# Attention phase: rescheduling the previous tile's output-projection and norm stages among the current tile's heads on the tensor, scalar and vector engines

A Trainium2 kernel in raw Bass, reviewed for correctness before it was run.

## The reference

~~~python
import jax, jax.numpy as jnp
from jax import lax
import numpy as np
D_MODEL = 1024
BATCH = 1
SEQ = 128
DEPTH = 1
DEC_BATCH = 1
DEC_SEQ = 1024
PAST_LEN = 128
F32 = jnp.float32
GRID_W = 64
EPS = 1e-6
NEG = -1e30
M_HEADS = 4
M_WIDTH = D_MODEL // 2
M_DH = M_WIDTH // M_HEADS
M_CHUNK = 64
A_HEADS = 8
A_KV = 2
A_REP = A_HEADS // A_KV
A_DH = (D_MODEL // 2) // A_HEADS
WINDOW = 128
BLOCK = 128
ROPE_BASE = 10000.0
IN_SIZES = (M_WIDTH, M_WIDTH, M_WIDTH, M_WIDTH, 4 * M_HEADS, A_HEADS * A_DH, A_KV * A_DH, A_KV * A_DH)
IN_COLS = 4 * M_WIDTH + 4 * M_HEADS + (A_HEADS + 2 * A_KV) * A_DH
N_KEYS = 128
N_EXPERTS = N_KEYS * N_KEYS
P_HEADS = 8
P_DKEY = 256
P_HALF = P_DKEY // 2
P_TOPK = 16
P_TOKBLK = 128
kernel_name = 'hybrid_mlstm_swa_peer_diffusion_step'
def rmsnorm(x, g):
    xf = x.astype(F32)
    y = xf * lax.rsqrt(jnp.mean(xf * xf, axis=-1, keepdims=True) + EPS)
    return (y * g.astype(F32)).astype(x.dtype)
def modulate(h, shift, scale):
    return h * (1 + scale[:, None, :]) + shift[:, None, :]
def split_cols(z):
    outs, off = [], 0
    for s in IN_SIZES:
        outs.append(z[..., off:off + s])
        off += s
    return outs
def rope_2d(x):
    T = x.shape[1]
    rows = T // GRID_W
    row = jnp.repeat(jnp.arange(rows, dtype=F32), GRID_W)
    col = jnp.tile(jnp.arange(GRID_W, dtype=F32), rows)
    half = A_DH // 2
    quarter = half // 2
    inv = ROPE_BASE ** (-jnp.arange(quarter, dtype=F32) / quarter)
    xf = x.astype(F32)
    def rot(xa, pos):
        ang = pos[:, None] * inv[None, :]
        cos = jnp.cos(ang)[None, :, None, :]
        sin = jnp.sin(ang)[None, :, None, :]
        x1, x2 = xa[..., :quarter], xa[..., quarter:]
        return jnp.concatenate([x1 * cos - x2 * sin, x1 * sin + x2 * cos], axis=-1)
    return jnp.concatenate([rot(xf[..., :half], row), rot(xf[..., half:], col)], axis=-1).astype(x.dtype)
def mlstm_chunkwise(q, k, v, li, lf, C0, n0, m0):
    B, T, H, dh = q.shape
    nc = T // M_CHUNK
    def chunks(a):
        return jnp.moveaxis(a.reshape((B, nc, M_CHUNK) + a.shape[2:]), 1, 0)
    lower = jnp.tril(jnp.ones((M_CHUNK, M_CHUNK), dtype=bool))
    def step(carry, inp):
        C, n, m = carry
        qc, kc, vc, lic, lfc = inp
        b = jnp.swapaxes(jnp.cumsum(lfc, axis=1), 1, 2)
        ig = jnp.swapaxes(lic, 1, 2)
        a_inter = b + m[..., None]
        d = jnp.where(lower, b[..., :, None] - b[..., None, :] + ig[..., None, :], -jnp.inf)
        m_t = jnp.maximum(a_inter, jnp.max(d, axis=-1))
        w_inter = jnp.exp(a_inter - m_t)
        s = jnp.einsum('blhd,bshd->bhls', qc, kc) * jnp.exp(d - m_t[..., None])
        num = (jnp.einsum('bhls,bshv->blhv', s, vc)
               + jnp.swapaxes(w_inter, 1, 2)[..., None] * jnp.einsum('blhk,bhkv->blhv', qc, C))
        den = jnp.sum(s, axis=-1) + w_inter * jnp.einsum('blhk,bhk->bhl', qc, n)
        den = jnp.maximum(jnp.abs(den), jnp.exp(-m_t))
        h = num / jnp.swapaxes(den, 1, 2)[..., None]
        m_new = m_t[..., -1]
        g = jnp.exp(b[..., -1:] - b + ig - m_new[..., None])
        decay = jnp.exp(b[..., -1] + m - m_new)
        C_new = decay[..., None, None] * C + jnp.einsum('bhs,bshk,bshv->bhkv', g, kc, vc)
        n_new = decay[..., None] * n + jnp.einsum('bhs,bshk->bhk', g, kc)
        return (C_new, n_new, m_new), h
    (C, n, m), hs = lax.scan(step, (C0, n0, m0), tuple(chunks(a) for a in (q, k, v, li, lf)))
    return jnp.moveaxis(hs, 0, 1).reshape(B, T, H, dh), (C, n, m)
def mlstm_mixer(mq, mk, mv, mo, gt, b_gates, mh_g, st_f, st_b):
    B, T, _ = mq.shape
    def heads(a):
        return a.astype(F32).reshape(B, T, M_HEADS, M_DH)
    q = heads(mq) * (M_DH ** -0.5)
    k = heads(mk)
    v = heads(mv)
    g = (gt.astype(F32) + b_gates.astype(F32)).reshape(B, T, 4, M_HEADS)
    li_f, lf_f = g[:, :, 0], jax.nn.log_sigmoid(g[:, :, 1])
    li_b, lf_b = g[:, :, 2], jax.nn.log_sigmoid(g[:, :, 3])
    h_f, fin_f = mlstm_chunkwise(q, k, v, li_f, lf_f, *st_f)
    def rev(a):
        return jnp.flip(a, axis=1)
    h_b, fin_b = mlstm_chunkwise(rev(q), rev(k), rev(v), rev(li_b), rev(lf_b), *st_b)
    h = h_f + rev(h_b)
    h = h * lax.rsqrt(jnp.mean(h * h, axis=-1, keepdims=True) + EPS) * mh_g.astype(F32).reshape(M_HEADS, M_DH)
    out = jax.nn.sigmoid(mo.astype(F32)) * h.reshape(B, T, M_WIDTH)
    return out.astype(mq.dtype), fin_f, fin_b
def sink_attend(s, sink, vals):
    sk = sink.astype(F32).reshape(1, A_KV, A_REP, 1, 1)
    mx = jnp.maximum(jnp.max(s, axis=-1, keepdims=True), sk)
    p = jnp.exp(s - mx)
    den = jnp.sum(p, axis=-1, keepdims=True) + jnp.exp(sk - mx)
    return jnp.einsum('bgrqk,bkgd->bqgrd', p / den, vals.astype(F32))
def attn_context(q, k, v, sink):
    B, S = q.shape[:2]
    nb = S // BLOCK
    scale = A_DH ** -0.5
    qb = jnp.moveaxis(q.astype(F32).reshape(B, nb, BLOCK, A_KV, A_REP, A_DH), 1, 0)
    kf = k.astype(F32)
    def one(qblk):
        s = jnp.einsum('bqgrd,bkgd->bgrqk', qblk, kf) * scale
        return sink_attend(s, sink, v)
    out = lax.map(one, qb)
    return jnp.moveaxis(out, 0, 1).reshape(B, S, A_HEADS * A_DH)
def attn_latent(q, k, v, kc, vc, sink):
    B, T = q.shape[:2]
    nb = T // BLOCK
    scale = A_DH ** -0.5
    qb = jnp.moveaxis(q.astype(F32).reshape(B, nb, BLOCK, A_KV, A_REP, A_DH), 1, 0)
    pad = ((0, 0), (BLOCK, BLOCK), (0, 0), (0, 0))
    def windows(a):
        ap = jnp.pad(a.astype(F32), pad).reshape(B, nb + 2, BLOCK, A_KV, A_DH)
        w = jnp.concatenate([ap[:, :-2], ap[:, 1:-1], ap[:, 2:]], axis=2)
        return jnp.moveaxis(w, 1, 0)
    kw, vw = windows(k), windows(v)
    qpos = jnp.arange(nb)[:, None] * BLOCK + jnp.arange(BLOCK)[None, :]
    kpos = jnp.arange(nb)[:, None] * BLOCK - BLOCK + jnp.arange(3 * BLOCK)[None, :]
    mask = ((kpos[:, None, :] >= 0) & (kpos[:, None, :] < T)
            & (jnp.abs(kpos[:, None, :] - qpos[:, :, None]) <= WINDOW))
    kcf, vcf = kc.astype(F32), vc.astype(F32)
    def one(args):
        qblk, kblk, vblk, mblk = args
        s_c = jnp.einsum('bqgrd,bkgd->bgrqk', qblk, kcf) * scale
        s_w = jnp.where(mblk, jnp.einsum('bqgrd,bkgd->bgrqk', qblk, kblk) * scale, NEG)
        s = jnp.concatenate([s_c, s_w], axis=-1)
        vals = jnp.concatenate([vcf, vblk], axis=1)
        return sink_attend(s, sink, vals)
    out = lax.map(one, (qb, kw, vw, mask))
    return jnp.moveaxis(out, 0, 1).reshape(B, T, A_HEADS * A_DH)
def peer(h, w_q, sub_a, sub_b, u_tab, v_tab):
    B, T, D = h.shape
    N = B * T
    x = h.reshape(N, D)
    q = (x @ w_q).astype(F32).reshape(N, P_HEADS, P_DKEY)
    sa = jnp.einsum('nhd,kd->nhk', q[..., :P_HALF], sub_a.astype(F32))
    sb = jnp.einsum('nhd,kd->nhk', q[..., P_HALF:], sub_b.astype(F32))
    va, ia = lax.top_k(sa, P_TOPK)
    vb, ib = lax.top_k(sb, P_TOPK)
    cand = (va[..., :, None] + vb[..., None, :]).reshape(N, P_HEADS, P_TOPK * P_TOPK)
    cidx = (ia[..., :, None] * N_KEYS + ib[..., None, :]).reshape(N, P_HEADS, P_TOPK * P_TOPK)
    top, pos = lax.top_k(cand, P_TOPK)
    eidx = jnp.take_along_axis(cidx, pos, axis=-1)
    gates = jax.nn.softmax(top, axis=-1).astype(h.dtype)
    nblk = N // P_TOKBLK
    def blk(args):
        xb, eb, gb = args
        a = jax.nn.gelu(jnp.einsum('pd,phkd->phk', xb, u_tab[eb]))
        return jnp.einsum('phk,phkd->pd', gb * a, v_tab[eb])
    out = lax.map(blk, (x.reshape(nblk, P_TOKBLK, D),
                        eidx.reshape(nblk, P_TOKBLK, P_HEADS, P_TOPK),
                        gates.reshape(nblk, P_TOKBLK, P_HEADS, P_TOPK)))
    return out.reshape(B, T, D).astype(h.dtype)
def trunk_layer(x, cvec, prm, ctx_cache):
    (w_ada, b_ada, n1, n2, w_in, b_g, mh_g, qg, kg, sink, w_out, pwq, psa, psb, pu, pv) = prm
    B, T, _ = x.shape
    sh1, sc1, g1, sh2, sc2, g2 = jnp.split(jax.nn.silu(cvec) @ w_ada + b_ada, 6, axis=-1)
    h = modulate(rmsnorm(x, n1), sh1, sc1)
    mq, mk, mv, mo, gt, aq, ak, av = split_cols(h @ w_in)
    q = rmsnorm(aq.reshape(B, T, A_HEADS, A_DH), qg)
    k = rmsnorm(ak.reshape(B, T, A_KV, A_DH), kg)
    v = av.reshape(B, T, A_KV, A_DH)
    if ctx_cache is None:
        zero = (jnp.zeros((B, M_HEADS, M_DH, M_DH), F32), jnp.zeros((B, M_HEADS, M_DH), F32),
                jnp.full((B, M_HEADS), NEG, F32))
        m_out, fin_f, fin_b = mlstm_mixer(mq, mk, mv, mo, gt, b_g, mh_g, zero, zero)
        a_out = attn_context(q, k, v, sink)
        new = (k, v, jnp.stack([fin_f[0], fin_b[0]], axis=1), jnp.stack([fin_f[1], fin_b[1]], axis=1),
               jnp.stack([fin_f[2], fin_b[2]], axis=1))
    else:
        kc, vc, C0, n0, m0 = ctx_cache
        C0, n0, m0 = C0.astype(F32), n0.astype(F32), m0.astype(F32)
        m_out, _, _ = mlstm_mixer(mq, mk, mv, mo, gt, b_g, mh_g,
                                  (C0[:, 0], n0[:, 0], m0[:, 0]), (C0[:, 1], n0[:, 1], m0[:, 1]))
        a_out = attn_latent(rope_2d(q), rope_2d(k), v, kc, vc, sink)
        new = None
    mix = jnp.concatenate([m_out, a_out.astype(x.dtype)], axis=-1) @ w_out
    x = x + g1[:, None, :] * mix
    h2 = modulate(rmsnorm(x, n2), sh2, sc2)
    x = x + g2[:, None, :] * peer(h2, pwq, psa, psb, pu, pv)
    return x, new
def setup_inputs(seed: int = 0) -> dict:
    key = jax.random.key(seed)
    ks = jax.random.split(key, 28)
    def nrm(k, shape, s=1.0):
        return (s * jax.random.normal(k, shape)).astype(F32)
    gate_base = jnp.tile(jnp.repeat(jnp.array([0.0, 3.0], F32), M_HEADS), 2)
    return {
        'x_prompt': nrm(ks[0], (BATCH, SEQ, D_MODEL)),
        'x_sample': nrm(ks[1], (DEC_BATCH, DEC_SEQ, D_MODEL)),
        'c': nrm(ks[2], (DEC_BATCH, D_MODEL)),
        'cache_attn_k': nrm(ks[3], (DEC_BATCH, DEPTH, PAST_LEN, A_KV, A_DH)),
        'cache_attn_v': nrm(ks[4], (DEC_BATCH, DEPTH, PAST_LEN, A_KV, A_DH)),
        'state_mlstm_C': nrm(ks[5], (DEC_BATCH, DEPTH, 2, M_HEADS, M_DH, M_DH)),
        'state_mlstm_n': nrm(ks[6], (DEC_BATCH, DEPTH, 2, M_HEADS, M_DH)),
        'state_mlstm_m': nrm(ks[7], (DEC_BATCH, DEPTH, 2, M_HEADS)),
        'c_ctx': nrm(ks[8], (D_MODEL,)),
        'w_ada': nrm(ks[9], (DEPTH, D_MODEL, 6 * D_MODEL), D_MODEL ** -0.5),
        'b_ada': nrm(ks[10], (DEPTH, 6 * D_MODEL), 0.01),
        'norm1_g': 1.0 + nrm(ks[11], (DEPTH, D_MODEL), 0.05),
        'norm2_g': 1.0 + nrm(ks[12], (DEPTH, D_MODEL), 0.05),
        'w_in': nrm(ks[13], (DEPTH, D_MODEL, IN_COLS), D_MODEL ** -0.5),
        'b_gates': gate_base + nrm(ks[14], (DEPTH, 4 * M_HEADS), 0.5),
        'mh_norm_g': 1.0 + nrm(ks[15], (DEPTH, M_WIDTH), 0.05),
        'q_norm_g': 1.0 + nrm(ks[16], (DEPTH, A_DH), 0.05),
        'k_norm_g': 1.0 + nrm(ks[17], (DEPTH, A_DH), 0.05),
        'sink_logits': nrm(ks[18], (DEPTH, A_HEADS)),
        'w_out': nrm(ks[19], (DEPTH, D_MODEL, D_MODEL), D_MODEL ** -0.5),
        'peer_w_q': nrm(ks[20], (DEPTH, D_MODEL, P_HEADS * P_DKEY), D_MODEL ** -0.5),
        'peer_sub_a': nrm(ks[21], (DEPTH, N_KEYS, P_HALF), P_HALF ** -0.5),
        'peer_sub_b': nrm(ks[22], (DEPTH, N_KEYS, P_HALF), P_HALF ** -0.5),
        'peer_u': nrm(ks[23], (DEPTH, N_EXPERTS, D_MODEL), D_MODEL ** -0.5),
        'peer_v': nrm(ks[24], (DEPTH, N_EXPERTS, D_MODEL), P_HEADS ** -0.5),
    }
def reference(x_prompt, x_sample, c, cache_attn_k, cache_attn_v, state_mlstm_C, state_mlstm_n,
              state_mlstm_m, c_ctx, w_ada, b_ada, norm1_g, norm2_g, w_in, b_gates, mh_norm_g,
              q_norm_g, k_norm_g, sink_logits, w_out, peer_w_q, peer_sub_a, peer_sub_b, peer_u, peer_v):
    def layer_params(l):
        return (w_ada[l], b_ada[l], norm1_g[l], norm2_g[l], w_in[l], b_gates[l], mh_norm_g[l],
                q_norm_g[l], k_norm_g[l], sink_logits[l], w_out[l], peer_w_q[l], peer_sub_a[l],
                peer_sub_b[l], peer_u[l], peer_v[l])
    xp = x_prompt
    cp = jnp.broadcast_to(c_ctx, (xp.shape[0], D_MODEL))
    ks_, vs_, Cs, ns, ms = [], [], [], [], []
    for l in range(DEPTH):
        xp, (k_l, v_l, C_l, n_l, m_l) = trunk_layer(xp, cp, layer_params(l), None)
        ks_.append(k_l)
        vs_.append(v_l)
        Cs.append(C_l)
        ns.append(n_l)
        ms.append(m_l)
    xs = x_sample
    for l in range(DEPTH):
        xs, _ = trunk_layer(xs, c, layer_params(l),
                            (cache_attn_k[:, l], cache_attn_v[:, l], state_mlstm_C[:, l],
                             state_mlstm_n[:, l], state_mlstm_m[:, l]))
    return (xp, xs, jnp.stack(ks_, axis=1), jnp.stack(vs_, axis=1), jnp.stack(Cs, axis=1),
            jnp.stack(ns, axis=1), jnp.stack(ms, axis=1))
_drawn_inputs = setup_inputs
def setup_inputs(seed=0):
    import zlib
    import numpy as np
    out = dict(_drawn_inputs(seed))
    spreads = {}
    factors = {'state_mlstm_C': 5.638,
     'state_mlstm_n': 8.0,
     'state_mlstm_m': 8.0,
     'mh_norm_g': 3.198,
     'q_norm_g': 7.988,
     'sink_logits': 44.354}
    for name, (base, spread) in spreads.items():
        noise = np.random.default_rng([zlib.crc32(name.encode()), seed]).standard_normal(out[name].shape)
        drawn = base * np.exp(spread * noise) if base else spread * noise
        out[name] = __import__('jax').numpy.asarray(drawn.astype(out[name].dtype))
    for name, factor in factors.items():
        out[name] = (out[name] * factor).astype(out[name].dtype)
    return out
~~~

## The kernel before

This version passed the check below.

Parts that the change does not touch are left out, as marked.

~~~python
from contextlib import ExitStack
from itertools import chain, repeat
import numpy as np
import concourse.bass as bass
from concourse import mybir
ALU = mybir.AluOpType
ACT = mybir.ActivationFunctionType
AX = mybir.AxisListType
F32 = mybir.dt.float32
U32 = mybir.dt.uint32
P = 128
D = 1024
KD = D // P
TILES = 9
COND = 2
MH, MW = 4, 512
AH, AKV, ADH = 8, 2, 64
QKH = AH + AKV
PH, TOPK = 8, 16
SLOTS = PH * TOPK
GROUP = 8
NSIDE = 2 * PH
ADA = 6 * D
IN_COLS = 4 * MW + QKH * ADH + AKV * ADH + 4 * MH
C_Q, C_K, C_V, C_O, C_A, C_R = (i * 512 for i in range(6))
REST = IN_COLS - C_R
EPS = 1e-6
NEG = -1e30
# ... lines 29 to 31 left out
class Count:
    def __init__(self, eng, sem, per=0, t=0, tick=None):
        self.eng, self.sem, self.base, self.k, self.tick = eng, sem, t * per, 0, tick
    def link(self, ins):
        self.k += 1
        ins.then_inc(self.sem, 1)
        self.eng.wait_ge(self.sem, self.base + self.k)
        if self.tick is not None:
            self.eng.sem_inc(self.tick, 1)
def conditioning(nc, g, io):
    CH = 512
    NCH = ADA // CH
    RING = 3
    with ExitStack() as ctx:
        def sb(name, shape, dt=F32):
            return ctx.enter_context(nc.sbuf_tensor(name, shape, dt))
        def sem(name):
            return ctx.enter_context(nc.semaphore(name))
# ... lines 50 to 58 left out
        acc = [ctx.enter_context(nc.psum_tensor(f"ada_acc{j}", [P, CH], F32)) for j in range(RING)]
        colT = ctx.enter_context(nc.psum_tensor("ada_colT", [P, 4, KD, COND], F32))
        rowB = [ctx.enter_context(nc.psum_tensor(f"ada_rowB{j}", [P, CH], F32)) for j in range(2)]
# ... lines 62 to 78 left out
        with nc.Block() as block:
# ... lines 80 to 154 left out
            def _(dve):
                c = Count(dve, s_dve)
                dve.wait_ge(s_exp, 1)
                dve.wait_ge(s_small, 48)
                c.link(dve.tensor_scalar(silu[:], silu[:], 1.0, None, ALU.add))
                c.link(dve.reciprocal(silu[:], silu[:]))
                dve.tensor_tensor(silu[:], silu[:], cond[:], ALU.mult).then_inc(s_silu, 1)
                for j in range(RING):
# ... lines 163 to 171 left out
                dve.wait_ge(s_rt, 1)
                c.link(dve.reciprocal(g.rstd[:], g.rstd[:]))
                dve.wait_ge(s_col, 1)
                for i in range(2):
                    c.link(dve.tensor_copy(g.shift[:, i], colT[:, 2 * i]))
                    c.link(dve.tensor_scalar(g.scale[:, i], colT[:, 2 * i + 1], 1.0, None, ALU.add))
                    c.link(dve.tensor_tensor(g.scale[:, i], g.scale[:, i],
                                             norms[:, i].unsqueeze(2).to_broadcast([P, KD, COND]), ALU.mult))
# ... lines 180 to 187 left out
def project_in(nc, g, io):
    with ExitStack() as ctx:
        def sb(name, shape, dt=F32):
            return ctx.enter_context(nc.sbuf_tensor(name, shape, dt))
        def sem(name):
            return ctx.enter_context(nc.semaphore(name))
        def psum(name):
            return ctx.enter_context(nc.psum_tensor(name, [P, 512], F32))
# ... lines 196 to 240 left out
        MID = 6
        with nc.Block() as block:
# ... lines 243 to 360 left out
            def _(dve):
# ... lines 362 to 365 left out
                def tile(t, cnd, first=False):
# ... lines 367 to 374 left out
                    NQ = AH * ADH
                    NK = QKH * ADH
# ... lines 377 to 387 left out
                    dve.wait_ge(s_rt, t + 1)
                    c.link(dve.reciprocal(rms[:], rms[:]))
                    c.link(dve.tensor_tensor(hv, hv, rms[:].unsqueeze(2).to_broadcast([P, QKH, ADH]), ALU.mult))
                    dve.tensor_tensor(heads[:, 0:NK], heads[:, 0:NK], g10[:], ALU.mult).then_inc(s_normed, 1)
# ... lines 392 to 419 left out
def mlstm(nc, g, io):
    ROW = TILES * P
    with ExitStack() as ctx:
        def sb(name, shape, dt=F32):
            return ctx.enter_context(nc.sbuf_tensor(name, shape, dt))
        def sem(name):
            return ctx.enter_context(nc.semaphore(name))
        def psum(name, shape):
            return ctx.enter_context(nc.psum_tensor(name, shape, F32))
# ... lines 429 to 479 left out
        MID = 3
        with nc.Block() as block:
# ... lines 482 to 626 left out
            def _(dve):
# ... lines 628 to 638 left out
                for d in range(2):
# ... lines 640 to 663 left out
                    dve.tensor_copy(rows[d][32:32 + MH, :], inter[d][:])
                    dve.tensor_scalar(rows[d][64:64 + MH, :], mx[d][:], -1.0, None, ALU.mult)
                    last_negM = chunks(negM[d][:])[:, :, end:end + 1].to_broadcast([MH, TILES, P])
                    dve.tensor_tensor(chunks(rows[d][96:96 + MH, :]), chunks(rows[d][0:MH, :]), last_negM,
                                      ALU.add).then_inc(s_rows, 1)
                def step(t, state, first=False):
                    for d in range(2):
# ... lines 671 to 691 left out
                        cc.link(dve.tensor_tensor(den[d][:], den[d][:], cols[d][:, 2, :], ALU.max))
                        cc.link(dve.reciprocal(den[d][:], den[d][:]))
                        dve.tensor_tensor(g.h_dir[d][:, ti, :].rearrange("p (h n) -> p h n", h=MH), num[d][:, :, 0:P],
                                          den[d][:].unsqueeze(2).to_broadcast([P, MH, P]), ALU.mult).then_inc(s_h, 1)
# ... lines 696 to 698 left out
def attend(nc, g, io):
    with ExitStack() as ctx:
        def sb(name, shape, dt=F32):
            return ctx.enter_context(nc.sbuf_tensor(name, shape, dt))
        def sem(name):
            return ctx.enter_context(nc.semaphore(name))
        def psum(name):
            return ctx.enter_context(nc.psum_tensor(name, [P, 512], F32))
# ... lines 707 to 724 left out
        sg = sb("at_sigmoid", [P, MW])
        hr = sb("at_hrms", [P, MH])
        mix = sb("at_mix", [P, D])
        mixT = sb("at_mixT", [P, KD, P])
# ... lines 729 to 751 left out
        s_hm = sem("at_h_meansq")
        s_hrt = sem("at_h_sqrt")
        s_sge = sem("at_gate_exp")
        s_hr = sem("at_h_rms_ready")
        s_mixm = sem("at_mix_mlstm")
        s_dif = sem("at_sink_diff")
# ... lines 758 to 778 left out
        FRONT, TAIL = 5, 3
        POOLS = 3
        def interleave(t, front, tail):
            work = iter(()) if isinstance(t, int) and t == 0 else tail
            if not (isinstance(t, int) and t == TILES):
                front(t, work)
            for _ in work:
                pass
        def run(eng, front, tail):
            interleave(0, front, None)
            interleave(1, front, tail(0, 0))
            with eng.Fori(2, TILES) as t:
                interleave(t, front, tail(t - 1, 1))
            interleave(TILES, front, tail(TILES - 1, 1))
        with nc.Block() as block:
# ... lines 794 to 801 left out
                    sp.dma_start(qT[:].rearrange("p h n -> p (h n)"), g.aqT_dram[t]).then_inc(s_q, 16)
                    sp.dma_start(mask[:], io.att_mask[t]).then_inc(s_q, 16)
                load(0, True)
                sp.dma_start(x[:], io.x[0]).then_inc(s_x, 16)
                for k in range(KD):
                    sp.dma_start(w_out[:, k, :], io.w_out[k * P:(k + 1) * P, :]).then_inc(s_wo, 16)
                with sp.Fori(1, TILES) as t:
                    load(t)
                    sp.wait_ge(s_x1, t * 2)
                    sp.dma_start(g.x1_dram[t - 1], x1[:]).then_inc(s_x1o, 16)
                    sp.dma_start(x[:], io.x[t]).then_inc(s_x, 16)
                sp.wait_ge(s_x1, TILES * 2)
                sp.dma_start(g.x1_dram[TILES - 1], x1[:]).then_inc(s_x1o, 16)
                sp.wait_ge(s_x1o, TILES * 16)
            @block.gpsimd
            def _(pool):
                pool.wait_ge(s_small, 64)
                def tile(t, first=False):
                    c = Count(pool, s_pool, POOLS, t)
                    if not first:
                        pool.wait_ge(s_mixm, t)
                        pool.wait_ge(s_sc, t * AH)
                    pool.tensor_copy(kw[:], g.akT[:, :, bass.ds(t * P, 3 * P)]).then_inc(s_kw, 1)
                    c.link(pool.tensor_tensor(hs[:], g.h_dir[0][:, t, :], g.h_dir[1][:, t, :], ALU.add))
                    pool.tensor_tensor(hq[:], hs[:], hs[:], ALU.mult).then_inc(s_hs, 1)
                    pool.wait_ge(s_hr, t + 1)
                    hv = hs[:].rearrange("p (h n) -> p h n", h=MH)
                    c.link(pool.tensor_tensor(hv, hv, hr[:].unsqueeze(2).to_broadcast([P, MH, P]), ALU.mult))
                    c.link(pool.tensor_tensor(hs[:], hs[:], mhg[:], ALU.mult))
                    if not first:
                        pool.wait_ge(s_mT, t)
                    pool.tensor_tensor(mix[:, 0:MW], hs[:], sg[:], ALU.mult).then_inc(s_mixm, 1)
                tile(0, True)
                with pool.Fori(1, TILES) as t:
                    tile(t)
            @block.tensor
            def _(pe):
                def front(t, work):
                    first = isinstance(t, int) and t == 0
                    def score(h):
                        if not (first and h < 2):
                            pe.wait_ge(s_s, t * AH + (h - 1))
                        lo = (h % 2) * ADH
                        grp = h // (AH // AKV)
                        lhs = qT[lo:lo + ADH, h // 2, :]
                        pe.matmul(sP[h % 2][:, 0:P], lhs, ckT[lo:lo + ADH, grp, :], start=True, stop=True)
                        pe.matmul(sP[h % 2][:, P:4 * P], lhs, kw[lo:lo + ADH, grp, :],
                                  start=True, stop=True).then_inc(s_sc, 1)
                    def turn(h):
                        pe.wait_ge(s_p, t * AH + (h + 1))
                        if not (first and h < 2):
                            pe.wait_ge(s_pT, t * AH + (h - 1))
                        for j in range(4):
                            mm = pe.transpose(tP[h % 2][:, j * P:(j + 1) * P], p[h % 2][:, j * P:(j + 1) * P], g.ident[:])
                        mm.then_inc(s_pTp, 1)
                    def values(h):
                        pe.wait_ge(s_pT, t * AH + (h + 1))
                        if not first and h == 0:
                            pe.wait_ge(s_mixa, t)
                        c0 = (h // (AH // AKV)) * ADH
                        for j in range(4):
                            rhs = cv[:, c0:c0 + ADH] if j == 0 else g.av[:, t + (j - 1), c0:c0 + ADH]
                            mm = pe.matmul(aP[:, h * ADH:(h + 1) * ADH], pT[h % 2][:, j * P:(j + 1) * P], rhs,
                                           start=(j == 0), stop=(j == 3))
                        mm.then_inc(s_pv, 1)
                    pe.wait_ge(s_q, t * 32 + 32)
                    pe.wait_ge(s_kw, t + 1)
                    score(0)
                    for h in range(AH):
                        if h + 1 < AH:
                            score(h + 1)
                        turn(h)
                        if h > 0:
                            values(h - 1)
                        if h in (0, 1, 2, 6):
                            next(work, None)
                    values(AH - 1)
                def tail(t, cnd):
                    first = isinstance(t, int) and t == 0
                    pe.wait_ge(s_mixm, t + 1)
                    pe.wait_ge(s_mixa, t + 1)
                    if not first:
                        pe.wait_ge(s_h2a, t)
                        pe.wait_ge(s_h2d, t)
                    for k in range(KD):
                        mm = pe.transpose(uP[k // 4][:, (k % 4) * P:(k % 4 + 1) * P], mix[:, k * P:(k + 1) * P], g.ident[:])
                    mm.then_inc(s_mT, 1)
                    yield
                    if first:
                        pe.wait_ge(s_wo, 16 * KD)
                    pe.wait_ge(s_mTa, t + 1)
                    pe.wait_ge(s_mTd, t + 1)
                    for half in range(2):
                        for k in range(KD):
                            mm = pe.matmul(uP[2 - 2 * half][:], mixT[:, k, :], w_out[:, k, half * 512:(half + 1) * 512],
                                           start=(k == 0), stop=(k == KD - 1))
                        mm.then_inc(s_wo_mm, 1)
                        yield
                    pe.wait_ge(s_xn, t + 1)
                    for k in range(KD):
                        mm = pe.transpose(uP[1 + k // 4][:, (k % 4) * P:(k % 4 + 1) * P], xn[:, k * P:(k + 1) * P], g.ident[:])
                    mm.then_inc(s_xT, 1)
                    yield
                    pe.wait_ge(s_hTa, t + 1)
                    pe.wait_ge(s_hTd, t + 1)
                    for k in range(KD):
                        mm = pe.transpose(uP[k // 4][:, (k % 4) * P:(k % 4 + 1) * P], h2T[:, k, :], g.ident[:])
                    mm.then_inc(s_h2p, 1)
                pe.wait_ge(s_small, 64)
                run(pe, front, tail)
            @block.scalar
            def _(act):
                def front(t, work):
                    first = isinstance(t, int) and t == 0
                    if not first:
                        act.wait_ge(s_mixm, t)
                    act.activation(sg[:], g.mo[:, t, :], ACT.Exp, scale=-1.0).then_inc(s_sge, 1)
                    def weigh(h):
                        act.wait_ge(s_nm, t * AH + (h + 1))
                        if not (first and h < 2):
                            act.wait_ge(s_pTp, t * AH + (h - 1))
                        act.activation(p[h % 2][:], s[h % 2][:], ACT.Exp, bias=nmx[:, h:h + 1],
                                       accum_out=rs[:, h:h + 1]).then_inc(s_p, 1)
                    weigh(0)
                    for h in range(AH):
                        if h + 1 < AH:
                            weigh(h + 1)
                        act.wait_ge(s_pTp, t * AH + (h + 1))
                        if not (first and h < 2):
                            act.wait_ge(s_pv, t * AH + (h - 1))
                        act.activation(pT[h % 2][:], tP[h % 2][:], ACT.Copy).then_inc(s_pT, 1)
                        if h in (0, 4, 5):
                            next(work, None)
                        if h == 5:
                            act.wait_ge(s_hm, t + 1)
                            act.activation(hr[:], hr[:], ACT.Sqrt).then_inc(s_hrt, 1)
                    act.wait_ge(s_dif, t + 1)
                    act.activation(es[:], es[:], ACT.Exp).then_inc(s_es, 1)
                def tail(t, cnd):
                    first = isinstance(t, int) and t == 0
                    act.wait_ge(s_mT, t + 1)
                    act.activation(mixT[:, 4:8, :].rearrange("p k n -> p (k n)"), uP[1][:], ACT.Copy).then_inc(s_mTa, 1)
                    yield
                    act.wait_ge(s_x1, t * 2 + 2)
                    if not first:
                        act.wait_ge(s_h2o, t * 32)
                    act.activation(xn[:], x1[:], ACT.Square, accum_out=ss[:]).then_inc(s_sq, 1)
                    yield
                    act.wait_ge(s_ms, t + 1)
                    act.activation(ss[:], ss[:], ACT.Sqrt).then_inc(s_rt, 1)
                    yield
                    act.wait_ge(s_xT, t + 1)
                    for k in range(4, KD):
                        last = act.activation(h2T[:, k, :], uP[2][:, (k - 4) * P:(k - 3) * P], ACT.Identity,
                                              bias=g.shift[:, 1, k, cnd:cnd + 1], scale=g.scale[:, 1, k, cnd:cnd + 1])
                    last.then_inc(s_hTa, 1)
                    act.wait_ge(s_hTa, t + 1)
                    act.wait_ge(s_hTd, t + 1)
                    act.dma_start(g.h2T_dram[t], h2T[:].rearrange("p k n -> p (k n)")).then_inc(s_h2o, 16)
                    act.wait_ge(s_h2p, t + 1)
                    act.activation(h2[:, 512:D], uP[1][:], ACT.Copy).then_inc(s_h2a, 1)
                    act.wait_ge(s_h2a, t + 1)
                    act.wait_ge(s_h2d, t + 1)
                    act.dma_start(g.h2_dram[t], h2[:]).then_inc(s_h2o, 16)
                run(act, front, tail)
                act.wait_ge(s_h2o, TILES * 32)
            @block.vector
            def _(dve):
                def front(t, work):
                    first = isinstance(t, int) and t == 0
                    c = Count(dve, s_front, FRONT, t)
                    dve.wait_ge(s_hs, t + 1)
                    c.link(dve.tensor_reduce(hr[:], hq[:].rearrange("p (h n) -> p h n", h=MH), AX.X, ALU.add))
                    dve.tensor_scalar(hr[:], hr[:], 1.0 / P, EPS, ALU.mult, ALU.add).then_inc(s_hm, 1)
                    dve.wait_ge(s_q, t * 32 + 32)
                    for h in range(AH):
                        dve.wait_ge(s_sc, t * AH + (h + 1))
                        if not (first and h < 2):
                            dve.wait_ge(s_p, t * AH + (h - 1))
                        dve.sem_inc(g.s_tick, 1)
                        dve.tensor_tensor_reduce(out=s[h % 2][:], in0=sP[h % 2][:], in1=mask[:], scale=float(ADH) ** -0.5,
                                                 scalar=sink[:, h:h + 1], op0=ALU.add, op1=ALU.max,
                                                 accum_out=mxs[:, h:h + 1]).then_inc(s_s, 1)
                        dve.wait_ge(s_s, t * AH + (h + 1))
                        dve.tensor_scalar(nmx[:, h:h + 1], mxs[:, h:h + 1], -1.0, None, ALU.mult).then_inc(s_nm, 1)
                        if h == 1:
                            dve.wait_ge(s_sge, t + 1)
                            c.link(dve.tensor_scalar(sg[:], sg[:], 1.0, None, ALU.add))
                            c.link(dve.reciprocal(sg[:], sg[:]))
                        if h in (0, 3, 5, 6):
                            next(work, None)
                    dve.wait_ge(s_nm, t * AH + AH)
                    if not first:
                        dve.wait_ge(s_mixa, t)
                    dve.tensor_tensor(es[:], sink[:], nmx[:], ALU.add).then_inc(s_dif, 1)
                    dve.wait_ge(s_hrt, t + 1)
                    dve.reciprocal(hr[:], hr[:]).then_inc(s_hr, 1)
                    next(work, None)
                    dve.wait_ge(s_es, t + 1)
                    dve.wait_ge(s_p, t * AH + AH)
                    c.link(dve.tensor_tensor(es[:], es[:], rs[:], ALU.add))
                    c.link(dve.reciprocal(es[:], es[:]))
                    dve.wait_ge(s_pv, t * AH + AH)
                    if not first:
                        dve.wait_ge(s_mT, t)
                    dve.tensor_tensor(mix[:, MW:D].rearrange("p (h n) -> p h n", h=AH),
                                      aP[:].rearrange("p (h n) -> p h n", h=AH),
                                      es[:].unsqueeze(2).to_broadcast([P, AH, ADH]), ALU.mult).then_inc(s_mixa, 1)
                def tail(t, cnd):
                    first = isinstance(t, int) and t == 0
                    c = Count(dve, s_tail, TAIL, t)
                    dve.wait_ge(s_mT, t + 1)
                    dve.tensor_copy(mixT[:, 0:4, :].rearrange("p k n -> p (k n)"), uP[0][:]).then_inc(s_mTd, 1)
                    yield
                    dve.wait_ge(s_x, t * 16 + 16)
                    if not first:
                        dve.wait_ge(s_x1o, t * 16)
                    for half in range(2):
                        hc = slice(half * 512, (half + 1) * 512)
                        dve.wait_ge(s_wo_mm, t * 2 + (half + 1))
                        c.link(dve.tensor_tensor(x1[:, hc], uP[2 - 2 * half][:], g.gate1[:, cnd, hc], ALU.mult))
                        dve.tensor_tensor(x1[:, hc], x1[:, hc], x[:, hc], ALU.add).then_inc(s_x1, 1)
                    yield
                    dve.wait_ge(s_sq, t + 1)
                    dve.tensor_scalar(ss[:], ss[:], 1.0 / D, EPS, ALU.mult, ALU.add).then_inc(s_ms, 1)
                    yield
                    dve.wait_ge(s_rt, t + 1)
                    c.link(dve.reciprocal(ss[:], ss[:]))
                    dve.tensor_scalar(xn[:], x1[:], ss[:], None, ALU.mult).then_inc(s_xn, 1)
                    yield
                    dve.wait_ge(s_xT, t + 1)
                    if not first:
                        dve.wait_ge(s_h2o, t * 32)
                    for k in range(4):
                        last = dve.tensor_scalar(h2T[:, k, :], uP[1][:, k * P:(k + 1) * P], g.scale[:, 1, k, cnd:cnd + 1],
                                                 g.shift[:, 1, k, cnd:cnd + 1], ALU.mult, ALU.add)
                    last.then_inc(s_hTd, 1)
                    yield
                    dve.wait_ge(s_h2p, t + 1)
                    dve.tensor_copy(h2[:, 0:512], uP[0][:]).then_inc(s_h2d, 1)
                dve.wait_ge(s_small, 64)
                run(dve, front, tail)
def peer(nc, g, io):
    PAIR = 2 * GROUP
    TURNS = SLOTS // PAIR
    NG = NSIDE // 4
    LINKS = NG * 4 + 1 + 2 * 4 + 13
    BATCH = 2
    NB = PAIR // BATCH
    LOW = -3.0e38
    with ExitStack() as ctx:
        def sb(name, shape, dt=F32):
            return ctx.enter_context(nc.sbuf_tensor(name, shape, dt))
        def sem(name):
            return ctx.enter_context(nc.semaphore(name))
        w_q = sb("pe_w_q", [P, KD, 2 * D])
        subT = sb("pe_subT", [P, 2, P])
        h2T = sb("pe_h2T", [P, KD, P])
        qT = [sb(f"pe_qT{i}", [P, 4, P]) for i in range(2)]
        sc = sb("pe_scores", [P, NSIDE, P])
        rest = sb("pe_rest", [P, NSIDE, P])
        val = sb("pe_val", [P, NSIDE, TOPK])
        idx = sb("pe_idx", [P, NSIDE, TOPK], U32)
        idf = sb("pe_idf", [P, NSIDE, TOPK])
        cand = sb("pe_cand", [P, PH, TOPK * TOPK])
        crest = rest[:].rearrange("p (h s) k -> p h (s k)", s=2)
        top = sb("pe_top", [P, PH, TOPK])
        pos = sb("pe_pos", [P, PH, TOPK], U32)
        psel = sb("pe_pos_part", [P, 2, SLOTS], U32)
        pself = sb("pe_pos_partf", [P, 2, SLOTS])
        iota = sb("pe_iota", [P, TOPK])
        ab = sb("pe_ab", [P, 2, SLOTS])
        gsum = sb("pe_gsum", [P, PH])
        gex = sb("pe_gexp", [P, PH, TOPK])
        qP = [ctx.enter_context(nc.psum_tensor(f"pe_qP{i}", [P, 4, P], F32)) for i in range(2)]
        cP = [ctx.enter_context(nc.psum_tensor(f"pe_cP{i}", [P, 4, P], F32)) for i in range(2)]
# ... lines 1078 to 1087 left out
        acc = [ctx.enter_context(nc.psum_tensor(f"pe_acc{i}", [P, 512], F32)) for i in range(2)]
# ... lines 1089 to 1115 left out
        with nc.Block() as block:
# ... lines 1117 to 1144 left out
            def _(pool):
# ... lines 1146 to 1148 left out
                def turn(t, r, first=False):
                    n = t * TURNS + r
                    for half in range(2):
# ... lines 1152 to 1156 left out
                        for j in range(GROUP):
# ... lines 1158 to 1160 left out
                            pool.sem_inc(g.s_tick, 1)
                            pool.indirect_dma_start(out=ring[j][:], out_offset=None, in_=io.uv,
                                                    in_offset=bass.IndirectOffsetOnAxis(ap=idg[half][:, j:j + 1], axis=0),
                                                    ).then_inc(s_g[j], 16)
# ... lines 1165 to 1294 left out
            def _(dve):
                def top16(c, rows, src, left, v, ix, last_sem=None):
                    end = rows[-1]
                    for r in rows[:-1]:
                        dve.max(v[:, r, 0:8], src[:, r, :])
                    c.link(dve.max(v[:, end, 0:8], src[:, end, :]))
                    yield
                    for r in rows[:-1]:
                        dve.match_replace(left[:, r, :], v[:, r, 0:8], src[:, r, :], LOW)
                    c.link(dve.match_replace(left[:, end, :], v[:, end, 0:8], src[:, end, :], LOW))
                    yield
                    for r in rows[:-1]:
                        dve.max(v[:, r, 8:16], left[:, r, :])
                    c.link(dve.max(v[:, end, 8:16], left[:, end, :]))
                    for r in rows[:2]:
                        dve.max_index(ix[:, r, 0:8], v[:, r, 0:8], src[:, r, :])
                    yield
                    for r in rows[2:]:
                        ins = dve.max_index(ix[:, r, 0:8], v[:, r, 0:8], src[:, r, :])
                        if last_sem is not None and r == end:
                            ins.then_inc(last_sem, 1)
                    for r in rows[:-1]:
                        dve.max_index(ix[:, r, 8:16], v[:, r, 8:16], left[:, r, :])
                    c.link(dve.max_index(ix[:, end, 8:16], v[:, end, 8:16], left[:, end, :]))
                    yield
                def retrieval(c, t, n, h0=0, h1=PH):
                    H = h1 - h0
                    hh, ss = slice(h0, h1), slice(h0 * TOPK, h1 * TOPK)
                    for b in range(h0 // 2, h1 // 2):
                        dve.wait_ge(s_sc, t * NG + (b + 1))
                        dve.sem_inc(g.s_tick, 1)
                        yield from top16(c, range(4 * b, 4 * b + 4), sc, rest, val, idx, s_top)
                    v4 = val[:].rearrange("p (h s) k -> p h s k", s=2)[:, hh]
                    c4 = cand[:].rearrange("p h (a b) -> p h a b", a=TOPK)[:, hh]
                    c.link(dve.tensor_tensor(c4, v4[:, :, 0, :].unsqueeze(3).to_broadcast([P, H, TOPK, TOPK]),
                                             v4[:, :, 1, :].unsqueeze(2).to_broadcast([P, H, TOPK, TOPK]), ALU.add))
                    yield
                    for b in range(h0 // 4, h1 // 4):
                        yield from top16(c, range(4 * b, 4 * b + 4), cand, crest, top, pos)
                    dve.tensor_tensor(gex[:, hh, :], top[:, hh, :], top[:, hh, 0:1].to_broadcast([P, H, TOPK]),
                                      ALU.subtract).then_inc(s_gd, 1)
                    posf = pos[:].rearrange("p h k -> p (h k)")[:, ss]
                    c.link(dve.tensor_scalar(psel[:, 0, ss], posf, 4, None, ALU.logical_shift_right))
                    c.link(dve.tensor_scalar(psel[:, 1, ss], posf, TOPK - 1, None, ALU.bitwise_and))
                    c.link(dve.tensor_copy(pself[:, :, ss], psel[:, :, ss]))
                    c.link(dve.tensor_copy(idf[:, 2 * h0:2 * h1, :], idx[:, 2 * h0:2 * h1, :]))
                    yield
                    i4 = idf[:].rearrange("p (h s) k -> p h s k", s=2)[:, hh]
                    for side, hit in enumerate((cand[:], crest)):
                        h3 = hit[:, hh].rearrange("p h (a b) -> p (h a) b", a=TOPK)
                        h4 = hit[:, hh].rearrange("p h (a b) -> p h a b", a=TOPK)
                        c.link(dve.tensor_tensor(h3, pself[:, side, ss].unsqueeze(2).to_broadcast([P, H * TOPK, TOPK]),
                                                 iota[:].unsqueeze(1).to_broadcast([P, H * TOPK, TOPK]), ALU.is_equal))
                        yield
                        c.link(dve.tensor_tensor(h4, h4, i4[:, :, side, :].unsqueeze(2).to_broadcast([P, H, TOPK, TOPK]),
                                                 ALU.mult))
                        yield
                        c.link(dve.tensor_reduce(ab[:, side, ss], h3, AX.X, ALU.add))
                        yield
                    c.link(dve.scalar_tensor_tensor(g.eidx[:, t, ss], ab[:, 0, ss], float(P), ab[:, 1, ss], ALU.mult, ALU.add))
                    dve.wait_ge(s_ge, n)
                    c.link(dve.tensor_reduce(gsum[:, hh], gex[:, hh, :], AX.X, ALU.add))
                    c.link(dve.reciprocal(gsum[:, hh], gsum[:, hh]))
                    dve.tensor_tensor(g.gates[:, t, ss].rearrange("p (h k) -> p h k", h=H), gex[:, hh, :],
                                      gsum[:, hh].unsqueeze(2).to_broadcast([P, H, TOPK]), ALU.mult).then_inc(s_route, 1)
# ... lines 1360 to 1362 left out
                idle = iter(())
                def turn(t, r, work):
                    n = t * TURNS + r
                    for q in range(NB):
                        sl = slice(q * BATCH, (q + 1) * BATCH)
                        for i in range(q * BATCH, (q + 1) * BATCH):
                            j = i % GROUP
                            dve.wait_ge(s_g[j], n * 32 + 16 * (i // GROUP + 1))
                            dve.tensor_tensor_reduce(out=ring[j][:, 0:D], in0=ring[j][:, 0:D], in1=h2[:],
                                                     scale=1.0, scalar=0.0, op0=ALU.mult, op1=ALU.add,
                                                     accum_out=dot[:, i:i + 1]).then_inc(s_dot, 1)
                        next(work, None)
                        dve.wait_ge(s_gelu, n * NB + (q + 1))
                        dve.tensor_tensor(w[:, sl], gelu[:, sl], g.gates[:, t, bass.ds(r * PAIR + q * BATCH, BATCH)],
                                          ALU.mult).then_inc(s_w, 1)
                def tile(t, cnd, more=True, rest_of_0=None):
                    dve.wait_ge(s_h, t * 16 + 16)
                    dve.sem_inc(g.s_tick, 1)
                    if more:
                        work = retrieval(Count(dve, s_mid, LINKS, t, g.s_tick), t + 1, t + 3)
                        if rest_of_0 is not None:
                            work = chain(rest_of_0, work)
                        else:
                            work = chain(repeat(None, NB + 4), work)
                        for r in range(TURNS):
                            turn(t, r, work)
                        for _ in work:
                            pass
                    else:
# ... lines 1392 to 1408 left out
def program(nc, tensors):
# ... lines 1410 to 1435 left out
    with ctx:
        def sb(name, shape, dt=F32):
            return ctx.enter_context(nc.sbuf_tensor(name, shape, dt))
        def dram(name, shape):
            return nc.dram_tensor(name, shape, F32, kind="Internal").ap()
# ... lines 1441 to 1450 left out
        g.s_w_in = ctx.enter_context(nc.semaphore("w_in_in"))
        g.s_tick = ctx.enter_context(nc.semaphore("tick"))
        g.s_new_kv = ctx.enter_context(nc.semaphore("new_kv_ready"))
# ... lines 1454 to 1459 left out
        with ExitStack() as mixers:
            def msb(name, shape, dt=F32):
                return mixers.enter_context(nc.sbuf_tensor(name, shape, dt))
# ... lines 1463 to 1465 left out
            with ExitStack() as weights:
                g.w_in = weights.enter_context(nc.sbuf_tensor("w_in", [P, KD, IN_COLS], F32, side="right"))
# ... lines 1468 to 1477 left out
def layout(inputs):
    A = {k: np.asarray(v) for k, v in inputs.items()}
# ... lines 1480 to 1483 left out
    GRID_W = 64
    T = (TILES - 1) * P
# ... lines 1486 to 1489 left out
    for pos in (tok // GRID_W, tok % GRID_W):
        ang = pos.astype(np.float32)[:, None] * inv[None, :]
        cos += [np.cos(ang)] * 2
        sin += [-np.sin(ang), np.sin(ang)]
# ... lines 1494 to 1498 left out
    mask[0, :, 2 * P:3 * P] = 0.0
    q = np.arange(P)[:, None]
    for t in range(1, TILES):
        kpos = (t - 2) * P + np.arange(3 * P)[None, :]
        ok = (kpos >= 0) & (kpos < T) & (np.abs(kpos - ((t - 1) * P + q)) <= P)
        mask[t, :, :P] = 0.0
# ... lines 1505 to 1509 left out
    return {
# ... lines 1511 to 1517 left out
        "head_norm": spread(np.concatenate([np.tile(A["q_norm_g"][0], AH), np.tile(A["k_norm_g"][0], AKV)])),
        "trig": trig.reshape(TILES, P, 2 * ADH),
        "m0": A["state_mlstm_m"][0, 0].T,
        "c0": np.concatenate([A["state_mlstm_C"][0, 0], A["state_mlstm_n"][0, 0][..., None]], axis=-1).transpose(0, 2, 1, 3),
        "cache_kT": np.concatenate([ck, ck], axis=1).transpose(1, 0, 2),
        "cache_v": A["cache_attn_v"][0, 0].reshape(P, AKV * ADH),
# ... lines 1524 to 1531 left out
OUTS = {
# ... lines 1533 to 1537 left out
def kernel(**inputs):
# ... lines 1539 to 1542 left out
    for name, a in layout(inputs).items():
        a = np.ascontiguousarray(a)
        arrays[f"arg_{name}"] = a
        tensors[name] = nc.dram_tensor(f"arg_{name}", a.shape, mybir.dt.from_np(a.dtype), kind="ExternalInput").ap()
    for name, shape in OUTS.items():
        tensors[name] = nc.dram_tensor(f"result_{name}", shape, F32, kind="ExternalOutput").ap()
# ... lines 1549 to 1551 left out
    half = AKV * ADH
    cn = cn.transpose(0, 2, 1, 3)[None, None]
    return (y[0][None], y[1:].reshape(1, (TILES - 1) * P, D),
            kv[:, :half].reshape(1, 1, P, AKV, ADH), kv[:, half:].reshape(1, 1, P, AKV, ADH),
            np.ascontiguousarray(cn[..., :P]), np.ascontiguousarray(cn[..., P]), m[..., 0].reshape(1, 1, 2, MH))
~~~

## The change

The attention phase runs tile t's heads while tile t-1's tail (output projection, residual, second norm, transposes) is fed in piecewise from generators. The change moves the later tail stages to earlier heads and splits the scalar tail after its `h2T` half. Most of the chain then finishes under the head loop instead of after it. The mLSTM head-norm square root and reciprocal also move up, to heads 4 and 5, so GpSimd can produce its half of `mix` sooner.

~~~diff
--- before.py
+++ after.py
@@ -872,9 +872,9 @@
                             score(h + 1)
                         turn(h)
                         if h > 0:
                             values(h - 1)
-                        if h in (0, 1, 2, 6):
+                        if h in (0, 1, 2, 5, 7):
                             next(work, None)
                     values(AH - 1)
                 def tail(t, cnd):
                     first = isinstance(t, int) and t == 0
@@ -929,11 +929,11 @@
                         act.wait_ge(s_pTp, t * AH + (h + 1))
                         if not (first and h < 2):
                             act.wait_ge(s_pv, t * AH + (h - 1))
                         act.activation(pT[h % 2][:], tP[h % 2][:], ACT.Copy).then_inc(s_pT, 1)
-                        if h in (0, 4, 5):
+                        if h in (0, 3, 4, 6):
                             next(work, None)
-                        if h == 5:
+                        if h == 4:
                             act.wait_ge(s_hm, t + 1)
                             act.activation(hr[:], hr[:], ACT.Sqrt).then_inc(s_hrt, 1)
                     act.wait_ge(s_dif, t + 1)
                     act.activation(es[:], es[:], ACT.Exp).then_inc(s_es, 1)
@@ -954,8 +954,9 @@
                     for k in range(4, KD):
                         last = act.activation(h2T[:, k, :], uP[2][:, (k - 4) * P:(k - 3) * P], ACT.Identity,
                                               bias=g.shift[:, 1, k, cnd:cnd + 1], scale=g.scale[:, 1, k, cnd:cnd + 1])
                     last.then_inc(s_hTa, 1)
+                    yield
                     act.wait_ge(s_hTa, t + 1)
                     act.wait_ge(s_hTd, t + 1)
                     act.dma_start(g.h2T_dram[t], h2T[:].rearrange("p k n -> p (k n)")).then_inc(s_h2o, 16)
                     act.wait_ge(s_h2p, t + 1)
@@ -987,17 +988,17 @@
                         if h == 1:
                             dve.wait_ge(s_sge, t + 1)
                             c.link(dve.tensor_scalar(sg[:], sg[:], 1.0, None, ALU.add))
                             c.link(dve.reciprocal(sg[:], sg[:]))
-                        if h in (0, 3, 5, 6):
+                        if h in (0, 3, 4, 5, 6):
                             next(work, None)
+                        if h == 5:
+                            dve.wait_ge(s_hrt, t + 1)
+                            dve.reciprocal(hr[:], hr[:]).then_inc(s_hr, 1)
                     dve.wait_ge(s_nm, t * AH + AH)
                     if not first:
                         dve.wait_ge(s_mixa, t)
                     dve.tensor_tensor(es[:], sink[:], nmx[:], ALU.add).then_inc(s_dif, 1)
-                    dve.wait_ge(s_hrt, t + 1)
-                    dve.reciprocal(hr[:], hr[:]).then_inc(s_hr, 1)
-                    next(work, None)
                     dve.wait_ge(s_es, t + 1)
                     dve.wait_ge(s_p, t * AH + AH)
                     c.link(dve.tensor_tensor(es[:], es[:], rs[:], ALU.add))
                     c.link(dve.reciprocal(es[:], es[:]))
~~~

## The check

The check is the build for the chip, then a run in the instruction-level simulator with its race detector on. The run must end, and the outputs must be finite and agree with the reference within bounds. The ways it can end:

A. it passes
B. a data race: two accesses to the same memory (SBUF, PSUM or DRAM) that nothing orders, a PSUM bank conflict among them
C. a semaphore race: a wait that different increments can meet, or an increment or clear that is not ordered with a wait and can change what the wait sees
D. deadlock or hang: instructions wait on each other for ever, whether the build finds the cycle, the simulator stops, or the run times out
E. NaN or inf turns up in an output or on the way
F. wrong values: finite, but they differ from the reference by more than the check allows
G. a read of memory that was never written or still holds another tile's data, or an access out of bounds
H. the build refuses the kernel: no space, an operand or instruction that the hardware rules do not allow, or a check of the builder such as low-precision accumulation
I. the chip stops the program with an error

## The review, before the run

Notation: the tail of tile T=t-1 runs inside front(t). S1–S5 are the tensor stages, A1–A5 the scalar stages and D1–D6 the vector stages. Counts below are relative to `t * AH`.

**Generator accounting.**
- Tensor has five stages and `h in (0, 1, 2, 5, 7)`. The fifth `next(work, None)` runs S5 to exhaustion.
- Scalar now has five stages and four calls at 0, 3, 4, 6. A5 is left to `for _ in work`.
- Vector has six stages and five calls at 0, 3, 4, 5, 6. D6 is left to the drain.
- Tile 0 uses an empty iterator, and the last drain runs every tail in its own order.

**Deadlock, the place that deserves the least trust.** The risk is a stage that waits for another engine's later head.
- D2 (vector h=3) needs both `s_wo_mm` increments. S3 sits at tensor h=2 and needs `s_p` 3 and `s_pT` 2, so scores up to `s_nm` 3, already issued.
- A2 (scalar h=3) follows `weigh(4)`, which needs `s_nm` 5. Vector gives that at h=4 before D3 waits on `s_sq`. `s_pTp` 4 and `s_pv` 2 come from tensor h=3 and h=2.
- A3 (scalar h=4) follows `weigh(5)`, which needs `s_nm` 6. Vector issues that at h=5 before D4 waits on `s_rt`. `s_pTp` 5 is `turn(4)` and `s_pv` 3 is `values(2)`; neither needs later vector work.
- The moved `dve.wait_ge(s_hrt, t + 1)` at h=5 is met by the scalar square root at h=4, under the same `s_nm` 6. At h=4 it would have closed a cycle; at h=5 it does not. Tile 0 obeys the same order without a tail.
- S4 (tensor h=5) needs `s_xn` from D4 at vector h=5. Vector h=5 needs `s_sc` 6, which is `score(5)` at tensor h=4. Vector h=6 needs `s_sc` 7, issued before S4.
- D5 (vector h=6) needs `s_xT` from S4, whose predecessors need `s_p` 6 and `s_pT` 5, both from scalar h=4. Vector h=7 needs `score(7)`, right after S4.
- A4 (scalar h=6) needs `s_xT` and comes after `weigh(7)`, whose `s_nm` 8 vector gives after D5, which waits on no later scalar work.
- S5 (tensor h=7) needs `s_hTa` from A4 and `s_hTd` from D5. `turn(7)` precedes S5, and `pT(7)` needs only `s_pTp` 8 and `s_pv` 6, so `values(7)` after S5 can proceed.
- At the end, `es`, `s_mixa`, D6 and A5 run in an order with no cycle. The next S1 waits on `s_mixa`, `s_h2a` and `s_h2d`, all issued by then.

**PSUM.** The three `uP` tensors each fill one bank.
- S3 reuses `uP[0]` after `s_mTd`. S4 reuses `uP[1]` after `s_mTa` and `uP[2]` after `s_xn`, which follows D2.
- S5 reuses `uP[0]` after D2 and `uP[1]` after `s_hTd`. S1 waits on `s_h2a` and `s_h2d`.
- Scalar and vector never read the same `uP` bank unordered. The collision rule in the Trainium skill's "PSUM — Partial Sum Buffer" page is respected. S5 between `values(6)` and `values(7)` does not touch `aP`.

**SBUF reuse.**
- `hr`: reduce, square root and reciprocal are chained by `s_hm` and `s_hrt`. GpSimd reads after `s_hr`, and the next write waits on `s_hs` t+2, after that read.
- `sg`: its reciprocal is linked at h=1, before the vector engine raises `s_hr` at h=5, so GpSimd still reads a finished gate. The next `Exp` waits on `s_mixm`.
- `mix[:, 0:MW]` may now be written sooner, but still behind `pool.wait_ge(s_mT, t)`.
- `kw` is still held by `s_sc`, and `hq` by `s_hr`.
- `h2T`: S5 reads after both halves. The next writers wait on `s_xT` and, for the store, `s_h2o`. A5 rechecks `s_hTa` and `s_hTd` before its DMA.
- `xn`, `ss` and `x1` keep the `s_x1`, `s_sq`, `s_ms`, `s_rt` chain.

**Counts.** Vector links per front stay at 5 and per tail at 3; GpSimd stays at 3. Each moved increment still fires once per tile from the same engine, and `s_h2o` remains 32 per tile.

**Numerics, shapes and space** are unchanged; no operand or allocation was edited.

Chances: A 94%, B 1.5%, C 1%, D 2%, E 0.2%, F 0.6%, G 0.3%, H 0.3%, I 0.1%.
Forecast: A

## The result

The version passed the check.

## Which parts matter

Each of these was run through the same check:

- the change without its part at lines 876 to 876 (from `if h in (0, 1, 2, 6):`) of the kernel before: passed the check
- the change without its part at lines 991 to 993 (from `if h in (0, 3, 5, 6):`) of the kernel before: deadlocked ("DeadlockException: Deadlock detected! / simulate(): machine quiescent with 11 timeline(s) still parked — deadlock: /   core 0 I-1671: parked on SemWait { wait: SyncWait { sync_type: semaphore, id: 193, ant_name: Some("at_h_rms_ready"), wait_mode: sem_ge_imm, wait_value: Some(1), wait_reg: None }, receive_overhead_ns: 35 }")
- the change without its part at lines 997 to 999 (from `dve.wait_ge(s_hrt, t + 1)`) of the kernel before: failed with a data race ("RaceCondition: Single-core race (core 0) / WRITE(at_hrms) without proper synchronization with prior op READ(at_hrms) which is Pool instruction #88, but this WRITE is only synchronized with Pool instructions through #87. / Prior Instruction I-1671 :  PL TensorTensor wait:S[at_h_rms_ready]>=1 out=[dt.float32@at_h_set:[[512, 128], [1, 512]]] in=[dt.float32@at_h_set:[[512, 128], [1, 512]], dt.float32@at_hrms_set:[[4, 128], [1, 4], [0, 128]]] op=AluOpType.mult  update:S[at_pool_chain]++1")

## Why

**The moved reciprocal.** `hr` holds the mLSTM head-norm statistic. The vector engine reduces into it, the scalar engine takes its square root, and the vector engine inverts it. GpSimd then multiplies by it.
- The change moves `dve.reciprocal(hr[:], hr[:]).then_inc(s_hr, 1)` from after the head loop to h=5. It must happen exactly once per tile, and two runs decide this.
- With the insertion left out, both placements are gone and nothing shown increments `s_hr`. GpSimd reaches `pool.wait_ge(s_hr, t + 1)` in `tile(0, True)`, where the value is 1. The tool reports I-1671 parked on `at_h_rms_ready` with `wait_value: Some(1)`. This is a missing increment, not a cycle.
- With the removal left out, the reciprocal runs twice. The first increment releases GpSimd's read of `hr`. The second write's own wait is on `s_hrt`, which is already met, and no earlier wait on the vector engine covers that read.
- The tool reports a WRITE of `at_hrms` against the GpSimd read I-1671, ordered only through the GpSimd instruction before it. That fits the multiply that raises `s_hs`. The message does not name the writer, but the second reciprocal fits: the next tile's reduce waits for a later `s_hs`, behind the read.
- In the full change the next write of `hr` is that reduce, behind `dve.wait_ge(s_hs, t + 1)` of the following trip.

**Where the wait on `s_hrt` stands.** The scalar square root comes at its h=4, after `weigh(5)`, which waits for the sixth `s_nm` of the tile. The vector engine issues that increment at its h=5, before the new wait. One head earlier, the vector engine would wait for the square root before issuing what `weigh(5)` needs, and both would stop (not run).

**The other vector and scalar stages.** The same one-head margin holds twice more.
- The second scalar stage at h=3 follows `weigh(4)`, which needs the fifth `s_nm`. The vector engine issues it at h=4 before its third stage waits on `s_sq`.
- The third scalar stage at h=4 needs the sixth `s_nm`, which comes before the fourth vector stage waits on `s_rt`.

**The added `yield`.** The fourth scalar call now sits at h=6, so the `yield` after `last.then_inc(s_hTa, 1)` is needed.
- Without it, the scalar engine would reach `act.wait_ge(s_h2d, t + 1)` inside h=6, before its `es` Exp.
- The vector engine increments `s_h2d` only in its sixth stage, drained after `dve.wait_ge(s_es, t + 1)`. Each would wait for the other (not run). With the `yield`, that wait falls in the drain after the `es` Exp.

**The tensor stages.** The run that kept `if h in (0, 1, 2, 6):` passed, so the new tensor placement is not needed for correctness. With it, the fourth stage at h=5 comes after `score(6)`, so the vector engine can reach its fifth stage at h=6. The fifth stage at h=7 comes after `turn(7)`, and the scalar fourth stage at h=6 does not depend on it.

**PSUM and reuse.** No wait inside any stage was removed. After the first tile, the first tensor stage rewrites `uP[0]` and `uP[1]` behind `s_h2a` and `s_h2d`. The second and third rewrite `uP[2]` and `uP[0]` behind `s_mTa` and `s_mTd`, the fourth `uP[1]` and `uP[2]` behind `s_xn`, and the fifth `uP[0]` and `uP[1]` behind `s_hTa` and `s_hTd`. GpSimd may write its half of `mix` sooner, but still behind `pool.wait_ge(s_mT, t)`. The `sg` reciprocal at h=1 precedes the `s_hr` increment at h=5.

**Not settled.** No run varied the scalar calls, the `yield` or the vector stage positions alone. The insertion run changed the vector call list as well, but the lost increment explains its failure. The margins above rest on the code and the pass.

## On a chip

The pass leaves open whether the new schedule is faster on a chip; nothing shown measures it. The code keeps the `hr` square root directly after the tail's own Sqrt stage in steady trips, and the Trainium skill's "ScalarE: Activation LUTs" page charges about 2.7 µs for each switch between sets such as exp and sqrt, so the cost of those switches still has to be timed.

## The review in hindsight

The forecast was right. The deciding step was placing each stage at its head on every engine and comparing it with the scalar engine's one-head lookahead, as in "At h=4 it would have closed a cycle; at h=5 it does not."

The `hr` line, "GpSimd reads after `s_hr`, and the next write waits on `s_hs` t+2, after that read", names the ordering that a second reciprocal breaks in the race run. "Each moved increment still fires once per tile from the same engine" covers both failed runs.

One real gap: the review counted that "A5 is left to `for _ in work`" but did not say that the call at scalar h=6 needs the new `yield`. The wait on `s_h2d` in that stage and the vector drain after `s_es` show it in the code.

## What to carry to other kernels

When an instruction that signals a semaphore is moved, check that the removal and the insertion both happened. Here the run with neither copy deadlocked on the missing increment, and the run with both copies raced, because the second write was not ordered after the reader that the first had released. When generator stages are moved between loop trips, list for each engine what it has issued before each wait, including lookahead such as `weigh(h + 1)`. When a placement can be put back without failure, as the tensor one was here, the pass does not need the new placement; another placement may still deadlock and has to be checked in the same way.
